# A change to a kernel

A Trainium2 kernel in raw Bass. Each change is traced through the code before it is run; then its result is given, and at the end why.

## The inputs

From the reference program:

~~~python
D_MODEL = 2048
BATCH = 1
SEQ = 256
DEPTH = 2
N_MIXERS = 2
N_LAYERS_A = (DEPTH + 1) // 2
N_LAYERS_B = DEPTH // 2
DSA_PATTERNS = ((128, 1), (512, 4), (2048, 16))
DSA_GROUPS = len(DSA_PATTERNS)
DSA_HEADS = 16
DSA_HEAD_DIM = 128
DSA_WIDTH = DSA_HEADS * DSA_HEAD_DIM
DSA_BLOCK = 128
DSA_IN = 3 * DSA_GROUPS * DSA_WIDTH + DSA_WIDTH
MLA_HEADS = 16
MLA_Q_RANK = 512
MLA_KV_RANK = 512
MLA_NOPE = 128
MLA_ROPE = 64
MLA_V = 128
MLA_WIDTH = MLA_HEADS * MLA_V
MLA_IN = MLA_Q_RANK + MLA_KV_RANK + MLA_ROPE + MLA_WIDTH
MLA_QBLOCK = 128
ROPE_THETA = 10000.0
RMS_EPS = 1e-6
LN_EPS = 1e-5
DEEPNORM_ALPHA = (2 * DEPTH) ** 0.25
DEEPNORM_BETA = (8 * DEPTH) ** -0.25
CHUNK = 64
EPS = 1e-6
NEG = -1e30
CONV_K = 4
HD_A = 128
W_A = D_MODEL // 2
H_A = W_A // HD_A
LOOKBACK = 8
BAND = (LOOKBACK + 1) * CHUNK
REL_MAX = 256
H_B = 4
W_B = D_MODEL // 2
HD_B = W_B // H_B
FORGET_BIAS = 3.0
W_C = D_MODEL // 2
N_BLK_C = 8
BLK_C = W_C // N_BLK_C
C_RG = 8.0
HD_D = 128
def setup_inputs(seed=0):
    out = dict(first_inputs(seed))
    for name, value in second_inputs(seed + 1).items():
        if name != "x":
            out[name + "_2"] = value
    return out
def setup_inputs(seed=0):
    import zlib
    import numpy as np
    out = dict(_drawn_inputs(seed))
    spreads = {}
    factors = {'mla_q_norm': 8.0,
     'mla_kv_norm': 8.0,
     'ev_qn_gain_2': 8.0,
     'ev_kn_gain_2': 8.0,
     'ev_rel_bias_2': 4.734,
     'od_conv_c_b_2': 4.293,
     'od_gate_b_2': 6.961,
     'od_onorm_2': 3.558}
    for name, (base, spread) in spreads.items():
        noise = np.random.default_rng([zlib.crc32(name.encode()), seed]).standard_normal(out[name].shape)
        drawn = base * np.exp(spread * noise) if base else spread * noise
        out[name] = jnp.asarray(drawn.astype(out[name].dtype))
    for name, factor in factors.items():
        out[name] = (out[name] * factor).astype(out[name].dtype)
    return out
~~~

## The kernel

This version passes the check below. Parts that the changes do not touch are left out, as marked.

~~~python
from contextlib import ExitStack
import math
import numpy as np
import concourse.bass as bass
import concourse.mybir as mybir
F32 = mybir.dt.float32
F32R = mybir.dt.float32r
I32 = mybir.dt.int32
ALU = mybir.AluOpType
ACT = mybir.ActivationFunctionType
AX = mybir.AxisListType
P = 128
D = 2048
S = 256
TB = S // P
KT = D // P
N = 512
# ... lines 18 to 26 left out
AHEAD = 3
# ... lines 28 to 35 left out
class Marks:
    def __init__(self, sem, names):
        self.sem, self.n, self.names = sem, 0, []
        for name in names.split():
            name, _, k = name.partition("*")
# ... lines 41 to 43 left out
    def up(self, name):
        assert self.names[self.n % len(self.names)] == name, (name, self.names[self.n % len(self.names)])
        self.n += 1
        return self.sem, 1
    def at(self, turn, name):
        return self.sem, turn * len(self.names) + self.place[name] + 1
    def all(self, turns):
        return self.sem, turns * len(self.names)
def run(side):
    for _ in side:
        pass
def turns(n):
    for _ in range(n):
# ... lines 57 to 100 left out
def paced(side, n):
    for _ in side:
        for _ in range(n):
            yield
def bc(ap, dim, n):
    u = ap.unsqueeze(dim)
    shape = list(u.shape)
# ... lines 108 to 113 left out
def build_program(nc, a, out, layers=(0, 1, 2, 3)):
    assert tuple(layers) == (0, 1, 2, 3)
    ctx = ExitStack()
    with ctx:
# ... lines 118 to 121 left out
        def sem(name):
            return ctx.enter_context(nc.semaphore(name))
        raw = sb("raw", [P, 4, 4, N])
        whi = sb("whi", [P, 4, 2, N], F32R)
        wlo = sb("wlo", [P, 4, 2, N], F32R)
# ... lines 127 to 145 left out
        ps = ctx.enter_context(nc.psum_tensor("ps", [P, 8, N], F32))
        class Carve:
            def __init__(self, at=0):
                self.at = at
            def __call__(self, *shape):
                n = int(np.prod(shape))
                ap = work[:, self.at:self.at + n]
                self.at += n
                assert self.at <= WORK, self.at
                if len(shape) > 1:
                    names = "abcd"[:len(shape)]
                    ap = ap.rearrange(f"p ({' '.join(names)}) -> p {' '.join(names)}", **dict(zip(names, shape)))
# ... lines 158 to 166 stand in the diff
            [sem("gw_in"), sem("alog_in"), sem("dtb_in"), sem("onorm_in")]
        const = marks("const", "zero ident ones nhalf")
        setup_d = marks("setup_d", "zero vec")
        setup_p = marks("setup_p", "vec")
        rope_d = marks("rope_d", "pos ang*2 k0 k1 r*3 lim rc gt sub end")
        rope_a, rope_p = marks("rope_a", "raw tab"), marks("rope_p", "tab")
        m0_g = marks("m0_g", "iota zero first0 first1 band0 band1 same1 same2")
        m0_d = marks("m0_d", "bits0 low0 high0 bits1 low1 high1")
        xt_p, xt_a, xt_d = marks("xt_p", "t"), marks("xt_a", "hi"), marks("xt_d", "lo")
# ... lines 176 to 209 left out
        c3_d = marks("c3_d", "neg min relu sp sp1 sp2 sp4 gb xor b0 l0 b1 l1 b2 l2 b3 l3 b4 l4 b5 l5 b6 l6 diag")
        c3_a = marks("c3_a", "exp ln")
        dg_a = marks("dg_a", "rows read tanh al exp ln")
        dg_d = marks("dg_d", "rows beta dt neg min relu sp gg rg dec*2 dcol")
# ... lines 214 to 310 left out
        class L3:
# ... lines 312 to 317 left out
            sp, sp1, sp2, tmp8, hgb = c(8), c(8), c(8), c(8), c(16)
# ... lines 319 to 345 left out
        places, at = {}, 0
        for name, _, n in rows:
# ... lines 348 to 353 left out
        tokens = [slice(tb * P, (tb + 1) * P) for tb in range(TB)]
        def head_scales(h):
            return [small[:, 16 + 8 * (h % 4) + 2 * i:18 + 8 * (h % 4) + 2 * i] for i in range(4)]
        def xt_turn(layer, g, tb=None):
            if layer in (1, 2):
                return (8, 19)[layer - 1] + (g + PARTS if tb is None else PARTS * tb + g)
            return g if layer == 0 else 30 + g
        def part_of_bank(g, tb):
# ... lines 362 to 368 stand in the diff
            return n, [(lambda r, s=s: r[:, 2 * s:2 * s + 2, 0:n],
                        w[2 * pairs[2 * j + s] * P:2 * (pairs[2 * j + s] + 1) * P, c0:c0 + n]
                        .rearrange("(t p) n -> p t n", p=P)) for s in range(2)]
        def by_columns(w, cols, j):
            return N, [(lambda r, s=s: r[:, :, s * HALF:(s + 1) * HALF],
                        w[4 * j * P:4 * (j + 1) * P, cols[s]:cols[s] + HALF]
                        .rearrange("(t p) n -> p t n", p=P)) for s in range(2)]
        def by_block(w, c0, j):
            return N, [(lambda r, s=s: block_half(r[:, 2 * s:2 * s + 2]),
                        w[(8 * j + 4 * s) * P:(8 * j + 4 * s + 4) * P, c0:c0 + HALF].rearrange("(t p) n -> p t n", p=P))
# ... lines 379 to 384 stand in the diff
                            w[:, 2 * p * n + c:2 * p * n + c + m].rearrange("(t p) c -> p t c", p=P)) for o, c, m in places]
        def all_rows(w, c0, n):
            return n, [(lambda r, s=s: whole_half(r[:, 2 * s:2 * s + 2], n),
                        w[8 * s * P:8 * (s + 1) * P, c0:c0 + n].rearrange("(t p) n -> p t n", p=P)) for s in range(2)]
        def whole_half(v, n):
            return v[:, :, 0:n] if n > FEW else flat(v)[:, 0:8 * n].rearrange("p (t n) -> p t n", t=8)
        def low_at(n):
            return max(n, 32)
        def few_high(h, n):
            return flat(whi[:, h % 4])[:, 0:16 * low_at(n)].rearrange("p (t n) -> p t n", t=8)[:, :, 0:n]
        def few_low(h, n):
            return flat(whi[:, h % 4])[:, 0:16 * low_at(n)].rearrange("p (t n) -> p t n", t=8)[:, :, low_at(n):low_at(n) + n]
        def few_both(h, n):
            return flat(whi[:, h % 4])[:, 0:16 * low_at(n)].rearrange("p (t n) -> p t n", t=8)[:, :, 0:low_at(n) + n]
# ... lines 399 to 466 left out
        def weights():
            return (u for u in layers_weights() if u is not None)
        first_half, n_ = [0], 0
        for u in layers_weights():
            if u is None:
# ... lines 472 to 474 left out
        BESIDE = [((0, 1024), (2048, 3072), (4096, 5120), (6144, 7168)), ((6144, 7168), (8192, 9216), (10240, 0), (1024, 2048))]
        in_work = {first_half[n + 1] - 2 + j: at for n in range(2) for j, at in enumerate(BESIDE[n])}
        last_users = {first_half[n] + j: first_half[n] + j - 7 for n in (1, 2) for j in range(2, 6)}
        def half_of_weights(h):
            if h in in_work:
                return [work_r[:, o:o + 2 * N].rearrange("p (l n) -> p l n", l=2) for o in in_work[h]]
            return whi[:, h % 4], wlo[:, h % 4]
        nothing = iter(())
        widths = [n for n, _ in weights()]
        loaded = [0] * 4
# ... lines 485 to 497 stand in the diff
                if u >= 4:
                    sp.wait_ge(lo_done, 2 * (u - 4) + 2)
                for dst, src in halves:
                    sp.dma_start(dst(raw[:, u % 4]), src).then_inc(raw_in[u % 4], 16)
                if u == 3:
                    sp.dma_start(small[:, 8:8 + TB].bitcast(I32), a["positions"][0].rearrange("(p t) -> p t", t=TB),
                                 allow_slow_non_contiguous=True).then_inc(tab_in[0], 16)
                    sp.dma_start(L0.inv, row(a["inv_freq"], 96)).then_inc(tab_in[1], 16)
                if u == 8:
                    sp.wait_ge(*setup_d.at(0, "zero"))
                    for name, src, n in rows:
                        g, o = places[name] // P, places[name] % P
                        sp.dma_start(vrows[o:o + n, g, :], src).then_inc(vec_in, 16)
                if u in ROWS_AT:
                    q = ROWS_AT.index(u)
                    sp.wait_ge(*xt_p.at(7, "t"))
                    sp.dma_start(x[:, :, q * N:(q + 1) * N],
                                 a["x"][0].rearrange("(t p) d -> p t d", p=P)[:, :, q * N:(q + 1) * N]).then_inc(rows_in[q], 16)
            out_rows = out[0].rearrange("(t p) d -> p t d", p=P)
            for q in range(3):
                sp.wait_ge(*add_d.at(3, f"add{q}"))
                sp.dma_start(out_rows[:, :, q * N:(q + 1) * N], x[:, :, q * N:(q + 1) * N]).then_inc(x_out[q], 16)
            for tb in range(TB):
                sp.wait_ge(*add_d.at(3, f"add{3 + tb}"))
                sp.dma_start(out_rows[:, tb, 3 * N:D], x[:, tb, 3 * N:D]).then_inc(x_out[3 + tb], 16)
            for n in range(5):
                sp.wait_ge(x_out[n], 16)
        def tensor(pe):
            half = [0]
            def unit(side, k0, n, bank, start, stop, fine=False, then=None):
                for s in range(2):
                    h = half[0]
                    pe.wait_ge(lo_done, h + 1)
                    for l in range(2):
                        k = k0 + 2 * s + l
                        hi, lo = [half_[:, l, 0:n] for half_ in half_of_weights(h)]
# ... lines 534 to 542 left out
                    half[0] += 1
                    if fine:
                        next(side, None)
                    if s == 1 and then is not None:
                        then()
                    if not fine:
                        next(side, None)
            def block_by_rows(side, bank, wait_x):
# ... lines 551 to 561 stand in the diff
                                if k:
                                    pe.matmul(ps[:, bank + c, 0:S], lo[:, t, cols], xh[:, k, :], start=False, stop=False)
# ... lines 564 to 571 stand in the diff
                        half[0] += 1
                        next(side, None)
            def few_columns(side, n, bank, layer=None, between=None):
                for s in range(2):
                    h = half[0]
                    pe.wait_ge(lo_done, h + 1)
                    both_, hi = few_both(h, n), few_high(h, n)
                    for t in range(8):
                        k = 8 * s + t
                        if layer is not None and k % 2 == 0:
                            pe.wait_ge(*xt_d.at(xt_turn(layer, k // 2), "lo"))
# ... lines 583 to 592 left out
                    if s == 0 and between is not None:
                        between()
            def project(side, n, bank, fine=False, then=None):
                for j in range(4):
                    unit(side, 4 * j, n, bank, j == 0, j == 3, fine, then and then(j))
            def four(bank, src):
                for i in range(4):
                    m = pe.transpose(ps[:, bank, i * P:(i + 1) * P], src(i // 2, i % 2), ident[:, :])
                return m
            def keep_warm(n, bank):
                for _ in range(n):
# ... lines 604 to 610 stand in the diff
                            pe.wait_ge(*xt_d.at(xt_turn(layer, g - 4, 1), "lo"))
                        else:
                            pe.wait_ge(*xt_d.at(xt_turn(layer, g - 4), "lo"))
                    four(4 + g % 4, lambda l, tb: x[:, tb, (2 * g + l) * P:(2 * g + l + 1) * P]).then_inc(*xt_p.up("t"))
            def turn_part(layer, g, tb):
                pe.wait_ge(*ln_d.at(layer - 1, f"x{g}{tb}"))
                for l in range(2):
                    k = 2 * g + l
                    m = pe.transpose(part_of_bank(g, tb)[:, l], x[:, tb, k * P:(k + 1) * P], ident[:, :])
                m.then_inc(*xt_p.up("t"))
            def first_slab(layer):
                def three(h, g, l, tb):
                    k = 2 * g + l
                    o, (hi, lo) = ps[:, tb, :], [half_[:, l] for half_ in half_of_weights(h)]
# ... lines 625 to 627 left out
                for g in range(PARTS):
                    h = half[0] + g
                    pe.wait_ge(*xt_d.at(xt_turn(layer, g, 0), "lo"))
                    pe.wait_ge(lo_done, h + 1)
# ... lines 632 to 638 left out
                for g in range(PARTS):
                    pe.wait_ge(*xt_d.at(xt_turn(layer, g, 1), "lo"))
# ... lines 641 to 645 left out
                    elif g == 1:
                        turn_x(layer, (3,))
                for g in range(PARTS, 8):
                    h = half[0]
                    pe.wait_ge(*xt_d.at(xt_turn(layer, g), "lo"))
                    pe.wait_ge(lo_done, h + 1)
                    for l in range(2):
                        for tb in range(TB):
                            m = three(h, g, l, tb)
                        if l == 0 and g < 7:
                            turn_x(layer, (g + 1,))
                    m.then_inc(half_done, 1)
                    half[0] += 1
            def turning_x(layer):
                def then(j):
                    return (lambda: turn_x(layer, (2 * j, 2 * j + 1))) if j < 3 else None
# ... lines 662 to 678 left out
            def last_unit(k0, bank):
                for tb in range(TB):
                    for s in range(2):
                        h = half[0] + s
                        pe.wait_ge(lo_done, h + 1)
                        for l in range(2):
                            k = k0 + 2 * s + l
                            hi, lo = whi[:, h % 4, l], wlo[:, h % 4, l]
# ... lines 687 to 695 left out
            def last_units(k0, bank, layer):
                for tb in range(TB):
                    for s in range(4):
                        h = half[0] + s
                        pe.wait_ge(lo_done, h + 1)
                        for l in range(2):
                            k = k0 + 2 * s + l
                            hi, lo = [half_[:, l] for half_ in half_of_weights(h)]
# ... lines 704 to 754 left out
            def tables():
# ... lines 756 to 760 left out
                pe.wait_ge(*rope_a.at(0, "raw"))
# ... lines 762 to 768 left out
            def heads0(pair):
                yield
                for hh in range(2):
                    def scores():
                        for tb in range(TB):
                            for g in range(3):
                                q, k = L0.qk[:, 2 * g, hh, tokens[tb]], L0.qk[:, 2 * g + 1, hh, tokens[tb] if g else slice(0, S)]
                                o = slice((1 + g) * P, (2 + g) * P) if g else slice(0, S)
# ... lines 777 to 783 left out
                        for tb in range(TB):
                            for b, (g, kb) in enumerate(((0, 0), (0, 1), (1, tb), (2, tb))):
                                m = pe.matmul(ps[:, Q + 3, tokens[tb]], L0.pt[:, tb, b * P:(b + 1) * P],
                                              L0.vb[:, g, kb, hh * P:(hh + 1) * P], start=b == 0, stop=b == 3)
                        return m
                    if hh == 0:
                        pe.wait_ge(*p0_d.at(pair, "r5"))
                    yield from attend(2 * pair + hh, scores, turned, pv, 3, hh == 1)
# ... lines 792 to 801 stand in the diff
                    if s >= 2:
                        pe.wait_ge(*s0_d.at(pair, f"sum{s - 2}"))
                    elif pair:
                        pe.wait_ge(*e0_a.at(pair - 1, f"out{6 + s}"))
                    if s < 6:
                        block_by_rows(side, bank0(s), pair + s == 0)
                    else:
                        project(side, N, bank0(s),
# ... lines 810 to 812 left out
            def norms():
                pe.wait_ge(*rope_a.at(0, "raw"))
# ... lines 815 to 819 left out
            def unit_of_heads(side, kind):
                for s in range(2):
                    h = half[0]
                    pe.wait_ge(lo_done, h + 1)
                    for l in range(2):
                        k = 4 * kind + 2 * s + l
                        first, last = s + l == 0, s + l == 2
                        for g in range(2 if kind else 3):
                            o = ps[:, 2 * kind + g // 2, g % 2 * S:(g % 2 + 1) * S]
                            hi, lo = whi[:, h % 4, l, g * P:(g + 1) * P], wlo[:, h % 4, l, g * P:(g + 1) * P]
                            pe.matmul(o, hi, xh[:, k, :], start=first and g != 1, stop=False)
                            pe.matmul(o, lo, xh[:, k, :], start=False, stop=False)
                            m = pe.matmul(o, hi, xl[:, k, :], start=False, stop=last and g != 0)
                        if kind:
                            hi, lo = whi[:, h % 4, l, S:N], wlo[:, h % 4, l, S:N]
                            for tb in range(TB):
                                o = ps[:, 3, tb * S:(tb + 1) * S]
                                pe.matmul(o, xh[:, k, tokens[tb]], hi, start=first and tb == 0, stop=False)
# ... lines 838 to 942 left out
            def gate_vectors():
# ... lines 944 to 948 left out
                for name, src, o in (("rli", L2.li, 0), ("rlf", L2.lf, S)):
                    pe.transpose(ps[0:4, 7, o:o + P], src[:, 0], ident[:, :])
                    pe.transpose(ps[0:4, 7, o + P:o + S], src[:, 1], ident[:, :]).then_inc(*mg_p.up(name))
                yield from turns(5)
                pe.wait_ge(*mg_d.at(0, "e"))
                for name, src, o in (("acol", L2.ra, 0), ("ecol", L2.rb, 8)):
                    pe.transpose(ps[:, 7, o:o + 4], src[0:4, 0:P], ident[0:4, 0:4])
                    pe.transpose(ps[:, 7, o + 4:o + 8], src[0:4, P:S], ident[0:4, 0:4]).then_inc(*mg_p.up(name))
# ... lines 957 to 1140 left out
            pe.wait_ge(*xt_d.at(xt_turn(3, 4), "lo"))
            few_columns(nothing, 16, Q, 3, between=lambda: turn_x(3, (6, 7)))
            side = lanes(delta_gates, delta, lru, lambda n: nothing)
            free = [add_d.at(2, "add2"), add_d.at(2, "add4"), x3_a.at(0, "x"), x3_a.at(1, "x"), qk3_a.at(0, "qk"), v3_a.at(0, "v"), qk3_a.at(1, "qk"),
                    qk3_a.at(2, "qk"), v3_a.at(1, "v"), qk3_a.at(3, "qk"), z3_d.at(0, "z"), z3_d.at(1, "z")]
            for n in range(12):
                pe.wait_ge(*free[n])
                project(side, N, 2 * (n % 2), fine=True,
                        then=turning_y(3, [[z3_d.at(2, "z")], [], [], [], [z3_d.at(2, "mul")], []]) if n == 11 else None)
            last_product(3, side, [yt_d.at(29, "lo"), z3_d.at(3, "z")], [], [z3_d.at(3, "mul")], fine=True)
# ... lines 1151 to 1164 stand in the diff
                         whole_half(raw[:, u % 4, 2 * (h % 2):2 * (h % 2) + 2], n)).then_inc(hi_done, 1)
            def unit_of_heads(side, then):
                next(side, None)
                split(half[0] + AHEAD)
                half[0] += 1
                next(side, None)
                split(half[0] + AHEAD)
                next(side, None)
# ... lines 1173 to 1175 left out
            def unit(side, fine=False, then=None):
                for s in range(2):
                    for step in range(3 if fine else 1):
                        if step == (1 if fine else 0):
                            split(half[0] + AHEAD)
# ... lines 1181 to 1184 left out
                    if s == 1 and then is not None:
# ... lines 1186 to 1188 left out
            def few_columns(side, between=None):
                for s in range(2):
                    split(half[0] + AHEAD)
                    for _ in range(4):
                        next(side, None)
                    half[0] += 1
                    if s == 0 and between is not None:
# ... lines 1196 to 1199 left out
            def turn_x(layer, groups=range(8)):
                for g in groups:
                    act.wait_ge(*xt_p.at(xt_turn(layer, g), "t"))
                    if layer < 2:
                        m = act.copy(xh[:, 2 * g:2 * g + 2, :], ps[:, 4 + g % 4, :].rearrange("p (l t) -> p l t", l=2))
                    else:
                        for l in range(2):
                            k = 2 * g + l
                            m = act.activation(xh[:, k, :], ps[:, 4 + g % 4, l * S:(l + 1) * S], ACT.Copy,
                                               scale=vcol(GAINS[layer], 1, k))
                    m.then_inc(*xt_a.up("hi"))
            def turning_x(layer):
                def then(j):
                    return (lambda: turn_x(layer, (2 * j, 2 * j + 1))) if j < 3 else None
# ... lines 1214 to 1242 left out
            def weights_of_next(layer):
                first = first_half[layer + 1]
                act.wait_ge(*hd_d.at((15, 31)[layer], "fin"))
                for h in range(first - 3, first + 4):
                    split(h)
                half[0] = first
            def first_slab(layer):
# ... lines 1250 to 1252 left out
                def quarter(q):
                    for tb in range(TB):
                        m = normalised(tb, slice(max(q * N, PARTS * S), (q + 1) * N))
                    m.then_inc(*ln_a.up(f"q{q - 1}"))
                def turned(g, tb):
                    act.wait_ge(*xt_p.at(xt_turn(layer, g, tb), "t"))
# ... lines 1259 to 1274 left out
                turn_x(layer, (3,))
                half[0] += 1
                for g in range(1, 8):
                    split(half[0] + AHEAD)
# ... lines 1279 to 1281 left out
                    if g < 5:
                        turn_x(layer, (g + 3,))
# ... lines 1284 to 1297 left out
            def gate(turn, src, c, scratch, half_scale=None):
                if half_scale is None:
                    act.activation(y[:, :, c], src, ACT.Copy, scale=0.5).then_inc(*g1_a.up("half"))
                    if turn:
                        act.wait_ge(*g1_d.at(turn - 1, "gate"))
                    act.activation(scratch, src, ACT.Tanh, scale=0.5).then_inc(*g1_a.up("tanh"))
                else:
                    for tb in range(TB):
                        m = act.activation(y[:, tb, c], src[:, tb], ACT.Copy, scale=half_scale[:, tb:tb + 1])
                    m.then_inc(*g1_a.up("half"))
                    act.wait_ge(*g1_d.at(turn - 1, "gate"))
                    for tb in range(TB):
                        m = act.activation(scratch[:, tb], src[:, tb], ACT.Tanh, scale=half_scale[:, tb:tb + 1])
                    m.then_inc(*g1_a.up("tanh"))
            def scaled(dst, src):
                for tb in range(TB):
                    m = act.activation(dst(tb), src(tb), ACT.Copy, scale=rstd[:, tb:tb + 1])
# ... lines 1315 to 1324 left out
            def table_rows(tb):
                if tb == 0:
                    act.wait_ge(*rope_d.at(0, "end"))
                for hf in range(2):
                    sg = 1.0 if hf == 0 else -1.0
                    o = slice(hf * 64, hf * 64 + 64)
                    act.activation(L0.cosr[:, tb, o], L0.rc[:, tb, 0:64], ACT.Sin)
                    act.activation(L0.sinr[:, tb, o], L0.r[:, tb, 0:64], ACT.Sin, scale=sg)
                    o = slice(hf * 32, hf * 32 + 32)
                    act.activation(cosb[:, tb, o], L0.rc[:, tb, 64:96], ACT.Sin)
                    m = act.activation(sinb[:, tb, o], L0.r[:, tb, 64:96], ACT.Sin, scale=sg)
                if tb == 1:
                    m.then_inc(*rope_a.up("raw"))
# ... lines 1338 to 1356 left out
                if pair:
                    act.wait_ge(*hd_d.at(2 * pair - 1, "fin"))
                act.activation(L0.zs, L0.h[:, 9], ACT.Tanh).then_inc(*p0_a.up("z"))
                yield
                for hh in range(2):
                    yield from attend(2 * pair + hh, [L0.sm[:, 0], L0.sm[:, 1]], P ** -0.5, flat(L0.pt),
                                      flat4[:, 0:TB * N], 3, hh == 1)
            def beside0(pair, tables_):
# ... lines 1365 to 1374 stand in the diff
                    b = bank0(s)
                    if s < 6:
                        unit(side)
                        unit(side)
                        act.wait_ge(half_done, half[0])
                        if pair:
                            act.wait_ge(*p0_d.at(pair - 1, f"r{s}"))
                        act.copy(L0.h[:, s], ps[:, b:b + 2, 0:S]).then_inc(*e0_a.up(f"out{s}"))
# ... lines 1383 to 1395 left out
            def norms():
                act.wait_ge(*la_p.at(0, "tab"))
                for e in range(2):
                    for dst, o in ((L1.cost, 0), (L1.sint, S)):
                        m = act.copy(dst[64 * e:64 * e + 64].rearrange("p (i b) -> p i b", b=TB),
# ... lines 1401 to 1443 left out
            for slab in range(4):
                project(side, then=turning_c if slab == 3 else None)
                act.wait_ge(half_done, half[0])
                gate(slab, ps[:, 2 * (slab % 2):2 * (slab % 2) + 2, :], slice(slab * N, (slab + 1) * N), L1.scratch)
# ... lines 1448 to 1477 left out
            def attention2(pair):
# ... lines 1479 to 1485 left out
                for n, (dst, g) in enumerate(((L2.qt, L2.gq), (L2.kt, vcol("kn", 1)))):
                    act.wait_ge(*p2_p.at(pair, f"turn{n}"))
                    act.activation(dst, ps[:, Q + 2 + n, :].rearrange("p (h t) -> p h t", h=2), ACT.Copy, scale=g) \
# ... lines 1489 to 1506 left out
            def mlstm(head):
# ... lines 1508 to 1512 left out
                for n, dst in enumerate((L2.mqt, L2.mkt)):
                    act.wait_ge(*p4_p.at(head, f"turn{n}"))
                    act.activation(dst, ps[:, Q + n, :].rearrange("p (k t) -> p k t", k=2), ACT.Copy,
# ... lines 1516 to 1551 left out
            for s in range(2):
# ... lines 1553 to 1556 left out
                gate(4 + s, ps[:, 2 * s:2 * s + 2, :], slice(1024 + s * N, 1024 + (s + 1) * N), L2.scratch, hrstd)
# ... lines 1558 to 1575 left out
            def lru(pair):
# ... lines 1577 to 1602 left out
                for out_, func, w, done in ((v.A, ACT.Exp, L3.sp1, "A"), (v.A2, ACT.Exp, L3.sp2, "asq"), (v.L, ACT.Tanh, L3.sp, "th")):
# ... lines 1604 to 1618 left out
            def delta(pair):
# ... lines 1620 to 1628 left out
                def first_tap(n):
                    kind, dst = kinds[n]
# ... lines 1631 to 1633 left out
                    for hh in range(2):
                        m = act.activation(dst[:, hh], v.cpd[:, 2 * n + hh, L3.PAD - 3:L3.PAD - 3 + S], ACT.Copy,
# ... lines 1636 to 1695 left out
            few_columns(nothing, lambda: turn_x(3, (6, 7)))
# ... lines 1697 to 1722 left out
            for n, (arrived, which) in enumerate(((arrived_x, 0), (arrived_x, 1), (arrived_qk, 0), (arrived_v, 0), (arrived_qk, 1),
                                                  (arrived_qk, 2), (arrived_v, 1), (arrived_qk, 3), (arrived_z, 0),
                                                  (arrived_z, 1), (arrived_z, 2), (arrived_z, 3))):
                project(side, fine=True, then=turning_y(3) if n == 11 else None)
                act.wait_ge(half_done, half[0])
                arrived(which, 2 * (n % 2))
            last_product(3, side, fine=True)
# ... lines 1730 to 1736 stand in the diff
                hi, lo = half_of_weights(h)
                hi = hi[:, :, 0:n] if n > FEW else few_high(h, n)
                dve.tensor_tensor(lo[:, :, 0:n] if n > FEW else few_low(h, n),
                                  whole_half(raw[:, h // 2 % 4, 2 * (h % 2):2 * (h % 2) + 2], n),
                                  hi.bitcast(F32), ALU.subtract).then_inc(lo_done, 1)
            def unit_of_heads(side):
                next(side, None)
                split(half[0] + AHEAD)
                half[0] += 1
                next(side, None)
                split(half[0] + AHEAD)
# ... lines 1748 to 1750 left out
            def unit(side, fine=False, then=None):
                for s in range(2):
                    for step in range(3 if fine else 1):
                        if step == (2 if fine else 0):
                            split(half[0] + AHEAD)
# ... lines 1756 to 1759 left out
                    if s == 1 and then is not None:
# ... lines 1761 to 1763 left out
            def few_columns(side, between=None):
                for s in range(2):
                    split(half[0] + AHEAD)
                    for _ in range(4):
                        next(side, None)
                    half[0] += 1
                    if s == 0 and between is not None:
# ... lines 1771 to 1774 left out
            def turn_x(layer, groups=range(8)):
                for g in groups:
                    dve.wait_ge(*xt_a.at(xt_turn(layer, g), "hi"))
                    if layer < 2:
                        m = dve.tensor_tensor(xl[:, 2 * g:2 * g + 2, :], ps[:, 4 + g % 4, :].rearrange("p (l t) -> p l t", l=2),
                                              xh[:, 2 * g:2 * g + 2, :].bitcast(F32), ALU.subtract)
                    else:
                        for l in range(2):
                            k = 2 * g + l
                            m = dve.scalar_tensor_tensor(out=xl[:, k, :], in0=ps[:, 4 + g % 4, l * S:(l + 1) * S],
                                                         scalar=vcol(GAINS[layer], 1, k), in1=xh[:, k, :].bitcast(F32),
                                                         op0=ALU.mult, op1=ALU.subtract)
                    m.then_inc(*xt_d.up("lo"))
            def turning_x(layer):
                def then(j):
                    return (lambda: turn_x(layer, (2 * j, 2 * j + 1))) if j < 3 else None
                return then
            def turn_y(layer, i):
                place, bank = y_place(layer, i)
                dve.wait_ge(*yt_a.at(8 * layer + i, "hi"))
                dve.tensor_tensor(in_order(layer, xl, place), turned_back(layer, bank),
                                  in_order(layer, xh, place).bitcast(F32), ALU.subtract).then_inc(*yt_d.up("lo"))
# ... lines 1797 to 1804 left out
            def last_product(layer, side, alpha, fine=False):
# ... lines 1806 to 1812 left out
                def add(q):
                    b = out_bank(q)
                    c = slice(q * N, (q + 1) * N)
# ... lines 1816 to 1824 left out
                def last_add(tb):
                    c = slice(3 * N, D)
# ... lines 1827 to 1848 left out
                first = first_half[layer + 1]
                for h in range(first - 3, first + 4):
                    split(h)
                half[0] = first
            def first_slab(layer):
                turn = layer - 1
                def columns(g):
                    return slice(g * S, (g + 1) * S)
                def measured(tb):
                    c = slice(3 * N, D)
# ... lines 1859 to 1872 left out
                def centred(g, tb):
                    v = x[:, tb, columns(g)]
                    dve.scalar_tensor_tensor(out=v, in0=v, scalar=mv[:, tb, 0:1], in1=ln_gain[:, columns(g)],
                                             op0=ALU.subtract, op1=ALU.mult).then_inc(*ln_d.up(f"g{g}{tb}"))
# ... lines 1877 to 1882 left out
                def turned(g, tb):
                    dve.wait_ge(*xt_a.at(xt_turn(layer, g, tb), "hi"))
                    if layer < 2:
                        m = dve.tensor_tensor(xl[:, 2 * g:2 * g + 2, tokens[tb]], part_of_bank(g, tb),
                                              xh[:, 2 * g:2 * g + 2, tokens[tb]].bitcast(F32), ALU.subtract)
                    else:
                        for l in range(2):
                            k = 2 * g + l
                            m = dve.scalar_tensor_tensor(out=xl[:, k, tokens[tb]], in0=part_of_bank(g, tb)[:, l],
                                                         scalar=vcol(GAINS[layer], 1, k),
                                                         in1=xh[:, k, tokens[tb]].bitcast(F32),
                                                         op0=ALU.mult, op1=ALU.subtract)
                    m.then_inc(*xt_d.up("lo"))
# ... lines 1896 to 1927 left out
                turn_x(layer, (3,))
                half[0] += 1
                for g in range(1, 8):
                    split(half[0] + AHEAD)
# ... lines 1932 to 1934 left out
                    if g < 5:
                        turn_x(layer, (g + 3,))
# ... lines 1937 to 1969 left out
            def angles():
# ... lines 1971 to 1980 left out
                dve.tensor_scalar(L0.kk, L0.kk, magic, None, ALU.subtract).then_inc(*rope_d.up("k1"))
# ... lines 1982 to 2020 left out
            def rope0(pair):
                for n in range(6):
# ... lines 2023 to 2031 left out
                    for a_, b_ in ((slice(0, 64), slice(64, P)), (slice(64, P), slice(0, 64))):
# ... lines 2033 to 2046 left out
                        c = pair * HALF + hh * P
                        for tb in range(TB):
                            m = dve.scalar_tensor_tensor(out=y[:, tb, c:c + P], in0=ps[:, Q + 3, tokens[tb]],
                                                         scalar=rden[:, tb:tb + 1], in1=L0.zs[:, tb, hh * P:(hh + 1) * P],
                                                         op0=ALU.mult, op1=ALU.mult)
                        return m
                    parts = [(ps[:, Q + tb, :], L0.mask[:, tb], L0.sm[:, tb]) for tb in range(TB)]
                    yield from attend(2 * pair + hh, parts, P ** -0.5, fin, 3, hh == 1)
# ... lines 2055 to 2064 stand in the diff
                    if s < 6:
                        unit(side)
                        unit(side)
                        dve.wait_ge(*e0_a.at(pair, f"out{s}"))
                        dve.tensor_tensor(L0.h[:, s], L0.h[:, s], ps[:, bank0(s):bank0(s) + 2, S:N], ALU.add) \
                            .then_inc(*s0_d.up(f"sum{s}"))
                    else:
                        project(side, then=turning_y(0) if pair + s == 14 else None)
# ... lines 2073 to 2101 left out
            def attention1(quad):
                dve.wait_ge(*e1_a.at(quad, "out2"))
                dve.wait_ge(*(p1_d.at(quad - 1, "r") if quad else la_d.at(0, "k")))
                for r in range(0, P, 32):
                    o = slice(r ^ 32, (r ^ 32) + 32)
# ... lines 2107 to 2130 left out
            def turning_c(s):
                def turn():
                    for g in range(2):
                        dve.wait_ge(*ct_a.at(2 * s + g, "hi"))
                        for l in range(2):
                            k = 4 * s + 2 * g + l
                            m = dve.scalar_tensor_tensor(out=xl[:, k, :], in0=ps[:, 4 + g, l * S:(l + 1) * S],
                                                         scalar=vcol(("mq", "mk")[s], 1, 2 * g + l), in1=xh[:, k, :].bitcast(F32),
                                                         op0=ALU.mult, op1=ALU.subtract)
# ... lines 2140 to 2146 left out
            for slab in range(4):
                project(side, then=turning_c if slab == 3 else None)
                gate(slab, slice(slab * N, (slab + 1) * N), L1.scratch)
                if slab == 1:
                    run(side)
            for quad in range(4):
# ... lines 2153 to 2159 left out
                for _ in range(4):
# ... lines 2161 to 2192 left out
            def gate_vectors():
# ... lines 2194 to 2213 left out
                dve.tensor_tensor_scan(L2.rb[0:4], L2.rone[0:4], L2.rlf[0:4], 0.0, ALU.mult, ALU.subtract).then_inc(*mg_d.up("scan"))
                dve.wait_ge(*mg_d.at(0, "scan"))
                dve.tensor_tensor(L2.ra[0:4], L2.rli[0:4], L2.rb[0:4], ALU.subtract).then_inc(*mg_d.up("diff"))
# ... lines 2217 to 2225 left out
            def mlstm(head):
                c = slice(1024 + head * 256, 1024 + (head + 1) * 256)
# ... lines 2228 to 2273 left out
            for blk, (o, n) in enumerate(((0, P), (P, S))):
                off = L2.braw.offset + (2 * P - 1 if blk == 0 else 3 * P - 1)
                rev = bass.AP(L2.braw.tensor, off, [list(L2.braw.ap[0]), [3 * P, 8], [-1, n]])
# ... lines 2277 to 2285 left out
            for pair in range(4):
# ... lines 2287 to 2290 left out
                c = slice(pair * HALF, (pair + 1) * HALF)
# ... lines 2292 to 2296 left out
            for s in range(2):
                project(side)
                gate(4 + s, slice(1024 + s * N, 1024 + (s + 1) * N), L2.scratch)
# ... lines 2300 to 2306 left out
            def tap(j, out_, src, w):
                return dve.scalar_tensor_tensor(out=out_, in0=src[:, L3.PAD - 3 + j:L3.PAD - 3 + j + S], scalar=w, in1=out_,
# ... lines 2309 to 2338 left out
            def delta(pair):
# ... lines 2340 to 2343 left out
                KINDS = (("q", v.QT), ("k", v.KT), ("v", v.VT))
                def conv(n, j):
                    kind, dst = KINDS[n]
                    dve.wait_ge(*(dd.at(r, f"{kind}{j - 1}") if j > 1 else da.at(r, kind + "0")))
                    for hh in range(2):
                        m = tap(j, dst[:, hh], v.cpd[:, 2 * n + hh], vcol("cd", 1, 24 * j + 8 * n + 2 * pair + hh))
                    m.then_inc(*dd.up(kind + "012c"[j]))
                def silu(n):
                    kind, dst = KINDS[n]
                    dve.wait_ge(*dd.at(r, kind + "c"))
                    dve.wait_ge(*da.at(r, "th" + kind))
                    dve.scalar_tensor_tensor(out=flat(dst), in0=v.tanh[n], scalar=1.0, in1=flat(dst),
# ... lines 2356 to 2389 left out
                for hh, bank in ((0, b + 1), (1, b)):
# ... lines 2391 to 2395 left out
                    for n, (dst, o) in enumerate(((v.AD[:, 2 * hh], 0), (v.TRN[:, hh, 0:P], 1), (v.AD[:, 2 * hh + 1], 1))):
                        c = 12 + 2 * hh + o
                        m = dve.scalar_tensor_tensor(out=dst, in0=ps[:, bank, n * P:(n + 1) * P], scalar=sc[:, c:c + 1],
# ... lines 2399 to 2418 left out
                dve.tensor_tensor(v.u[:, :, 1], v.u[:, :, 1], two(b + 1), ALU.subtract).then_inc(*dd.up("a10"))
# ... lines 2420 to 2442 left out
            def delta_gates():
# ... lines 2444 to 2448 left out
                dve.tensor_scalar(L3.sp, lam, -1.0, 0.0, ALU.mult, ALU.max).then_inc(*c3_d.up("relu"))
# ... lines 2450 to 2463 left out
                dve.tensor_tensor(L3.gg, L3.gg, L3.gtmp, ALU.add).then_inc(*dg_d.up("sp"))
                dve.wait_ge(*dg_d.at(0, "sp"))
# ... lines 2466 to 2471 left out
                for tb in range(TB):
                    dve.tensor_tensor_scan(L3.rdec[0:8, tokens[tb]], L3.rone[0:8, tokens[tb]], L3.rg[0:8, tokens[tb]], 0.0,
                                           ALU.mult, ALU.subtract).then_inc(*dg_d.up(f"dec{tb}"))
# ... lines 2475 to 2480 left out
                dve.tensor_tensor(L3.sp, L3.sp, L3.tmp8, ALU.add).then_inc(*c3_d.up("sp"))
                dve.wait_ge(*c3_d.at(0, "sp"))
                dve.tensor_scalar(L3.sp1, L3.sp, -4.0, None, ALU.mult).then_inc(*c3_d.up("sp1"))
                dve.tensor_scalar(L3.sp2, L3.sp, -8.0, None, ALU.mult).then_inc(*c3_d.up("sp2"))
                dve.wait_ge(*c3_d.at(0, "sp2"))
                dve.tensor_scalar(L3.sp, L3.sp, 4.0, None, ALU.mult).then_inc(*c3_d.up("sp4"))
# ... lines 2487 to 2500 left out
            few_columns(nothing, lambda: turn_x(3, (6, 7)))
# ... lines 2502 to 2504 left out
            def gated(n):
                b = 2 * (n % 2)
                c = slice(n * N, (n + 1) * N)
# ... lines 2508 to 2523 left out
        def gpsimd(pool):
# ... lines 2525 to 2536 left out
            for tb in range(TB):
                m = L0.mask[:, tb, 0:S].rearrange("p (b k) -> p b k", b=TB)
                pool.affine_select(out=m, in_=m, compare_op=ALU.is_ge, fill=NEG, base=tb,
                                   pattern=[[-1, TB], [-2, P]], channel_multiplier=2).then_inc(*m0_g.up(f"first{tb}"))
            for tb in range(TB):
                m = L0.mask[:, tb, 0:S].rearrange("p (b k) -> p b k", b=TB)
                pool.wait_ge(*m0_g.at(0, f"first{tb}"))
# ... lines 2544 to 2651 left out
        def _(eng):
            tensor(eng)
        @block.scalar
        def _(eng):
            scalar(eng)
        @block.vector
        def _(eng):
            vector(eng)
        @block.gpsimd
        def _(eng):
            gpsimd(eng)
        @block.sync
        def _(eng):
# ... lines 2665 to 2683 left out
~~~

## The check

Each version is built for the chip and then run in the instruction-level simulator with its race detector on. The run must end, and the outputs must be finite and agree with the reference within bounds. A version can fail by a data race, a semaphore race, a deadlock, NaN or inf, wrong values, a read of memory that it has not written, or a refusal by the build. The simulator fills memory that was never written with NaN and refuses most reads of bytes that still belong to an earlier tile.

## Change 1, to the kernel above

~~~diff
--- before.py
+++ after.py
@@ -158,9 +158,10 @@
                 return ap
         raw_in = [sem(f"raw_in{j}") for j in range(4)]
         hi_done, lo_done, half_done = sem("hi_done"), sem("lo_done"), sem("half_done")
-        x_in = [sem(f"x_in{q}") for q in range(4)]
+        x_in = [sem(f"x_in{g}") for g in range(8)]
         rows_in = [sem(f"rows_in{q}") for q in range(4)]
-        first_in = [sem(f"first_in{h}") for h in range(4)]
+        first_in = [sem(f"first_in{g}") for g in range(8)]
+        first_hi, first_lo = sem("first_hi"), sem("first_lo")
         x_out = [sem(f"x_out{q}") for q in range(5)]
         vec_in, tab_in = sem("vec_in"), [sem("pos_in"), sem("inv_in")]
         ln_in, l2_in, l3_in = [sem("lng_in"), sem("lnb_in")], [sem("relb_in"), sem("ifb_in")], \
@@ -362,7 +363,7 @@
             return ps[:, 4 + g, tb * S:(tb + 1) * S].rearrange("p (l t) -> p l t", l=2)
         def x_there(layer, g):
             if layer == 0:
-                return x_in[g // 2], 16 * TB
+                return x_in[g], 16
             return ln_d.at(layer - 1, f"x{g}" if g >= PARTS else f"x{g}1") if layer < 3 else add_d.at(2, f"add{(0, 1, 2, 4)[g // 2]}")
         flat4 = ps[:, Q:Q + 4, :].rearrange("p b n -> p (b n)")
         def by_rows(w, c0, n, j, pairs=IN_ORDER):
@@ -379,6 +380,9 @@
                        for s in range(2)]
         def block_half(v):
             return flat(v).rearrange("p (t n) -> p t n", n=HALF)
+        def first_piece(tile, g):
+            h = g // 2
+            return block_half(tile[:, h] if tile is not raw else raw[:, h // 2, 2 * (h % 2):2 * (h % 2) + 2])[:, 2 * (g % 2):2 * (g % 2) + 2]
         def by_heads(w, p, n):
             places = [(e * P, e * n, P) for e in range(2)] + [(S + e * (n - P), e * n + P, n - P) for e in range(2)]
             return 2 * n, [(lambda r, o=o, m=m: r[:, :, o:o + m],
@@ -485,13 +489,11 @@
         for n_, (_, parts_) in enumerate(weights()):
             loaded.append(loaded[n_] + (16 * len(parts_) if n_ >= 2 else 0))
         def sync(sp):
-            first = [half_ for _, halves in list(weights())[0:2] for half_ in halves]
-            for q in range(4):
-                for tb in range(TB):
-                    sp.dma_start(x[:, tb, q * N:(q + 1) * N],
-                                 a["x"][0].rearrange("(p t) d -> p t d", t=TB)[:, tb, q * N:(q + 1) * N]).then_inc(x_in[q], 16)
-                dst, src = first[q]
-                sp.dma_start(dst(raw[:, q // 2]), src).then_inc(first_in[q], 16)
+            first = [src for _, halves in list(weights())[0:2] for _, src in halves]
+            for g in range(8):
+                c = slice(g * S, (g + 1) * S)
+                sp.dma_start(x[:, :, c], a["x"][0].rearrange("(p t) d -> p t d", t=TB)[:, :, c]).then_inc(x_in[g], 16)
+                sp.dma_start(first_piece(raw, g), first[g // 2][:, 2 * (g % 2):2 * (g % 2) + 2]).then_inc(first_in[g], 16)
             for u, (_, halves) in enumerate(weights()):
                 if u < 2:
                     continue
@@ -551,11 +553,16 @@
                 for u in range(2):
                     for s in range(2):
                         h = half[0]
-                        if wait_x:
-                            pe.wait_ge(*xt_d.at(xt_turn(0, 2 * h + 1), "lo"))
-                        pe.wait_ge(lo_done, h + 1)
+                        if not wait_x:
+                            pe.wait_ge(lo_done, h + 1)
                         hi, lo = block_half(whi[:, h % 4]), block_half(wlo[:, h % 4])
                         for t in range(4):
+                            g = 2 * h + t // 2
+                            if wait_x and t % 2 == 0:
+                                pe.wait_ge(*xt_d.at(xt_turn(0, g), "lo"))
+                                pe.wait_ge(lo_done if t else first_lo, h + 1)
+                            if wait_x and h + t == 1:
+                                turn_x(0, (1,))
                             k = 8 * u + 4 * s + t
                             for c in range(2):
                                 cols = slice(c * P, (c + 1) * P)
@@ -564,8 +571,8 @@
                                 m = pe.matmul(ps[:, bank + c, :], hi[:, t, cols], xx[:, :, k, :], start=k == 0, stop=k == KT - 1)
                                 if k == 0:
                                     m = pe.matmul(ps[:, bank + c, 0:S], lo[:, t, cols], xh[:, k, :], start=False, stop=False)
-                            if wait_x and t == 1 and h < 2:
-                                turn_x(0, (2 * h + 4, 2 * h + 5))
+                            if wait_x and t % 2 and g < 6:
+                                turn_x(0, (g + 2,))
                             if t == 1:
                                 next(side, None)
                         m.then_inc(half_done, 1)
@@ -604,7 +611,7 @@
                     pe.matmul(ps[:, bank, 0:P], ident[:, :], ident[:, :], start=True, stop=True)
             def turn_x(layer, groups=range(8)):
                 for g in groups:
-                    if layer in (1, 2) or g % 2 == 0:
+                    if layer < 3 or g % 2 == 0:
                         pe.wait_ge(*x_there(layer, g))
                     if g >= 4:
                         if layer in (1, 2) and g - 4 < PARTS:
@@ -792,10 +799,9 @@
             def beside0(pair, tables_):
                 return beside(paced(heads0(pair - 1), 3) if pair else tables_, 54, paced(rope0(pair), 3))
             pe.wait_ge(*const.at(0, "ident"))
-            keep_warm(10, 3)
-            turn_x(0, (0, 1))
-            keep_warm(4, 3)
-            turn_x(0, (2, 3))
+            keep_warm(7, 3)
+            turn_x(0, (0,))
+            keep_warm(7, 3)
             for pair in range(8):
                 side = beside0(pair, tables())
                 for s in range(8):
@@ -1151,14 +1157,11 @@
         def scalar(act):
             half = [0]
             def split(h):
-                if h >= 2 * len(widths):
+                if not 4 <= h < 2 * len(widths):
                     return
                 u = h // 2
-                if h < 4:
-                    act.wait_ge(first_in[h], 16)
-                else:
-                    act.wait_ge(raw_in[u % 4], loaded[u + 4])
-                if h >= 4 and h not in in_work:
+                act.wait_ge(raw_in[u % 4], loaded[u + 4])
+                if h not in in_work:
                     act.wait_ge(half_done, last_users.get(h, h - 3))
                 n = widths[u]
                 act.copy(half_of_weights(h)[0][:, :, 0:n] if n > FEW else few_high(h, n),
@@ -1365,10 +1368,15 @@
                 return beside(paced(heads0(pair - 1), 3) if pair else tables_, 54, paced(rope0(pair), 3))
             act.wait_ge(*const.at(0, "ones"))
             act.activation(small[:, 10:11], ones[:, 0:1], ACT.Sin)
-            for h in range(AHEAD):
-                turn_x(0, (2 * h, 2 * h + 1))
-                split(h)
-            turn_x(0, (6, 7))
+            def piece(g):
+                act.wait_ge(first_in[g], 16)
+                act.copy(first_piece(whi, g), first_piece(raw, g)).then_inc(hi_done if g % 2 else first_hi, 1)
+            for g in range(2):
+                turn_x(0, (g,))
+                piece(g)
+            for g in range(2, 8):
+                piece(g)
+                turn_x(0, (g,))
             for pair in range(8):
                 side = beside0(pair, tables())
                 for s in range(8):
@@ -1730,7 +1738,7 @@
         def vector(dve):
             half = [0]
             def split(h):
-                if h >= 2 * len(widths):
+                if not 4 <= h < 2 * len(widths):
                     return
                 dve.wait_ge(hi_done, h + 1)
                 n = widths[h // 2]
@@ -2055,10 +2063,16 @@
             def beside0(pair, tables_):
                 return beside(paced(heads0(pair - 1), 3) if pair else tables_, 54, paced(rope0(pair), 3))
             dve.memset(vrows, 0.0).then_inc(*setup_d.up("zero"))
-            for h in range(AHEAD):
-                turn_x(0, (2 * h, 2 * h + 1))
-                split(h)
-            turn_x(0, (6, 7))
+            def piece(g):
+                dve.wait_ge(hi_done if g % 2 else first_hi, g // 2 + 1)
+                dve.tensor_tensor(first_piece(wlo, g), first_piece(raw, g), first_piece(whi, g).bitcast(F32), ALU.subtract) \
+                    .then_inc(lo_done if g % 2 else first_lo, 1)
+            for g in range(2):
+                turn_x(0, (g,))
+                piece(g)
+            for g in range(2, 8):
+                piece(g)
+                turn_x(0, (g,))
             for pair in range(8):
                 side = beside0(pair, tables())
                 for s in range(8):
~~~

### Trace

1. The hunks, in order.
 - Semaphores: `x_in` and `first_in` grow from 4 to 8; `first_hi` and `first_lo` are new.
 - `x_there`: layer 0 waits `x_in[g], 16`.
 - `first_piece(tile, g)`: a two-row-block view of `raw`, `whi` or `wlo`.
 - `sync`: eight loads of `x` columns (256 wide), interleaved with eight weight pieces into `raw[:, 0:2]`.
 - `block_by_rows` (PE): waits per piece, `turn_x(0, (1,))` under `h + t == 1`, `turn_x(0, (g + 2,))` after odd `t`; PSUM banks 4 to 7, counter `xt_p`.
 - PE `turn_x`: the `x` wait is taken for every `g` below layer 3.
 - PE prologue: only group 0 is turned before the first block; `keep_warm` is 7 + 7 on bank 3.
 - ACT and DVE `split`: nothing for `h < 4`; ACT and DVE prologues: `piece(g)` and `turn_x(0, (g,))`.

2. Loads. For g = 5: `c` is columns 1280 to 1536, `x[:, :, c]` is [128, 2, 256], semaphore `x_in[5]` reaches 16. One DMA per semaphore, so 16 means that all has landed, as the Trainium skill says of DMA completion. `first` holds four sources of [128, 4, 256]; `first[2][:, 2:4]` goes to `first_piece(raw, 5)`: h = 2, `raw[:, 1, 0:2]` flattened to 1024 elements, four blocks of 256, blocks 2 and 3. Last, g = 7: h = 3, `raw[:, 1, 2:4]`, blocks 2 and 3. All four halves are covered, with matching shapes.

3. Weight pieces. ACT writes `first_piece(whi, g)` after `first_in[g]` ≥ 16; even g raises `first_hi`, odd g raises `hi_done`. DVE waits for `g // 2 + 1` on the same one: g = 4 waits `first_hi` ≥ 3, which is ACT's third even piece; g = 7 waits `hi_done` ≥ 4. DVE then raises `first_lo` or `lo_done` alike. PE at t = 0 waits `first_lo` ≥ h + 1 and at t = 2 `lo_done` ≥ h + 1. After the prologue `hi_done` and `lo_done` are 4, the value that four former splits would leave, so `split(4)` continues with `hi_done` ≥ 5 on DVE. The skip of `h < 4` does not lose an increment.

4. Does a new load overwrite a raw piece too early? SP at u = 4 waits `lo_done` ≥ 2, given by DVE piece 3, after pieces 0 to 2 on the in-order DVE; those pieces use `raw[:, 0]`. The Trainium skill states that the VectorE queue is strict FIFO, and ACT's reads precede the DVE pieces through `first_hi` and `hi_done`. This closes.

5. Now PE's first block, by hand. Prologue: `turn_x(0, (0,))` waits `x_in[0]`, writes bank 4, `xt_p` = 1. In `block_by_rows`, h = `half[0]` = 0.
 - t = 0: g = 0, waits `xt_d` for turn 0 and `first_lo` ≥ 1. `h + t` = 0.
 - t = 1: `h + t == 1`, so `turn_x(0, (1,))`: bank 5, `xt_p` = 2. After the matmuls `t % 2 and g < 6` holds: `turn_x(0, (2,))`, bank 6, `xt_p` = 3.
 - t = 2: g = 1, waits `xt_d` for turn 1.
 - t = 3: `turn_x(0, (3,))`, bank 7, `xt_p` = 4.
 Then `half[0] += 1`.

6. Second half, h = 1, t = 0: g = 2, `wait_x` true, waits `xt_d` for turn 2. Is `h + t == 1` met once only? Here h + t = 1 + 0 = 1, so the condition holds again, and `turn_x(0, (1,))` is issued a second time. The test was meant for h = 0, t = 1, yet it also picks (1, 0). Group 1 is transposed into bank 5 again and `.then_inc(*xt_p.up("t"))` makes `xt_p` = 5. `up` asserts only the name; `marks("xt_p", "t")` has a single name, so this assertion is quiet.

7. Is that second transpose itself a race on bank 5? PE has waited for `xt_d` turn 1 at h = 0, t = 2, and DVE's subtraction for group 1 followed ACT's copy through `xt_a`. Both readers of bank 5 have finished, and the repeated write is ordered. The harm is in the counter.

8. Who uses the count 5? ACT's `turn_x(0, (4,))` does `act.wait_ge(*xt_p.at(xt_turn(layer, g), "t"))`; `xt_turn(0, 4)` is 4, and `at` gives 4 * 1 + 0 + 1 = 5. The duplicate of group 1 meets it. The true transposes of group 4 come at the end of h = 1, t = 1: `turn_x(0, (g + 2,))` with g = 2, into bank 4, raising `xt_p` to 6. Thus ACT may run `act.copy(xh[:, 8:10, :], ps[:, 4, ...])` while PE has not yet written, or is writing, bank 4.

9. Does any other edge hold ACT back? Before that copy ACT runs piece 4, which waits only `first_in[4]`, and has passed `turn_x(0, (3,))`, meaning `xt_p` ≥ 4. None of these follows PE's group 4 transposes. In the other direction, PE before writing bank 4 waits `x_in[4]` and, for `g >= 4`, `xt_d` for turn g − 4 = 0, long met. It waits for nothing of ACT's group 4. So PE's write and ACT's read of bank 4 are unordered in both directions, and DVE's read after `xt_a` is no better held against the write. The Trainium skill also warns that a TensorE write and a ScalarE read in one bank and quadrant at once collide.

10. Remaining groups: group 5 raises `xt_p` to 7, group 6 to 8, group 7 to 9, while ACT waits for 6, 7, 8. Each is one early, with the same race on banks 5, 6 and 7. Later layers' absolute waits (turn 8 onward) inherit the surplus. The surplus makes waits pass early rather than never, so no deadlock follows from it. Whether left-out closing lines compare counts does not show.

11. Semaphore view: all `xt_p` increments come from PE in program order, so count 5 is always the same increment. It is the wrong producer rather than an ambiguous one, so this is not a semaphore race.

12. Weighing. Loads, pieces and counters of the weights hold. The duplicated `turn_x(0, (1,))` at (h, t) = (1, 0) is certain, and leaves bank 4 of PSUM accessed by PE and ACT with no order on every schedule. Stale values would follow too, but the race is met first by the detector. The forecast is a data race on PSUM bank 4 between PE's transpose of group 4 and ACT's copy of it.

Verdict before the run: it fails with a data race (chance of passing: 3 in 100).

### Result

The version failed with a data race.

~~~text
PsumBankConflict: PSUM bank conflict (core 0): Activation READ(ps) and the earlier PE WRITE(ps) both use PSUM bank 4, partitions 0-31, and nothing orders them: the earlier instruction is PE instruction #62 and engine Activation is only synchronized with PE instructions through #50.
Prior Instruction I-127 :  PE Matmult out=[dt.float32@ps_set+2432:[[4096, 128], [1, 128]]] in=[dt.float32@ident_set:[[128, 128], [1, 128]], dt.float32@x_set+3200:[[4096, 128], [1, 128]]] start_tensor_calc=True stop_tensor_calc=True is_transpose=True tile_size=(128, 128) tile_position=(0, 0)  update:S[xt_p]++1
Current Instruction I-13420 : ACT TensorCopy wait:S[xt_p]>=5 out=[dt.float32r@xx_set+2048:[[8192, 128], [1, 512]]] in=[dt.float32@ps_set+2048:[[4096, 128], [1, 512]]]  update:S[xt_a]++1
~~~

## Trying a fix

Step 6 found it: `h + t == 1` also holds at (1, 0). ACT's `S[xt_p]>=5` is met by the repeated group 1, PE #50 likely, while PE #62 writes group 4 to bank 4. Only (0, 1) may issue `turn_x(0, (1,))`.

~~~diff
--- before.py
+++ after.py
@@ -562,5 +562,5 @@
                                 pe.wait_ge(*xt_d.at(xt_turn(0, g), "lo"))
                                 pe.wait_ge(lo_done if t else first_lo, h + 1)
-                            if wait_x and h + t == 1:
+                            if wait_x and h == 0 and t == 1:
                                 turn_x(0, (1,))
                             k = 8 * u + 4 * s + t
~~~

Groups 0 to 7 are now each transposed once, so count 5 of `xt_p` is group 4 and every later absolute turn regains its producer. Groups 6 and 7 are turned in half 2, later than before, while `side` already advances. A left-out early wait or bank use in `tables` could then deadlock or collide. That risk seems small, as the printed counts of `hi_done`, `lo_done` and `xt_d` close. Chance of passing: 87 in 100.

The patched version passed the check.

The run confirms that one call for group 1 clears the reported conflict and that no later one shows in the simulator; the patched version was not run on a chip. The patch cures the fault, adds no wait and gives up nothing of the change. The forecast's risk in `tables` was a guess at left-out lines, and no deadlock or collision came of it. Equating PE #50 with the repeated group 1 stays an inference.

## Why change 1 failed

`at` names a count and not a group, so in layer 0 a wait on `xt_p` finds its producer only while each group raises it once and in turn. That rule comes from the code of `Marks`. Before the change, the prologue turned groups 0 to 3 and `t == 1 and h < 2` turned the rest, each once.

A chip could be harmed too (not run): PE's write and ACT's read can meet in bank 4, the collision that step 9 names, or ACT's read can come before the transposes of group 4 and take stale data.

The trace in hindsight. The forecast was right. Step 6 decided it by testing the condition at (h, t) = (1, 0), and step 8 matched the count to ACT's wait for group 4.

Step 10's groups 5 to 7, waiting for 6, 7 and 8 while the true counts are 7, 8 and 9, recount correctly, but the message reports only the bank 4 pair. The patched version bears out steps 2 to 4 as far as the simulator goes: the loads, the pieces and the skipped `split` stand unchanged there. Step 10 noted that left-out closing lines might compare counts; the verdict did not rest on them.

To carry over. When a loop-indexed condition such as a sum of two indices inserts a call that raises a counted semaphore, list every index pair that meets it, then recount which producer each absolute wait on that semaphore now meets.
